# A change to a kernel

A Trainium2 kernel in Tile for eight cores. Each change is traced through the code before it is run; then its result is given, and at the end why.

## The inputs

From the reference program:

~~~python
D_MODEL = 2048
BATCH = 1
SEQ = 512
DEPTH = 1
D_A = D_MODEL // 2
HEAD_SIZE = 64
N_HEADS_A = D_A // HEAD_SIZE
LORA_W = 64
LORA_A = 64
D_B = D_MODEL // 2
CONV_GROUPS = 16
CONV_WIDTH = 3
N_BRANCH = 2
RMS_EPS = 1e-6
GN_EPS = 64e-5
COLS_A = 3 * D_A + LORA_W + LORA_A
OFF_ZA = COLS_A
OFF_B = OFF_ZA + D_A
OFF_GATE = OFF_B + 4 * D_B
N_IN = OFF_GATE + N_BRANCH * D_MODEL
kernel_name = "hybrid_rwkv7_shortconv_gated_merge"
_drawn_inputs = setup_float32
def setup_float32(seed: int = 0) -> dict:
    key = jax.random.key(0)
    ks = jax.random.split(key, 24)
    L, D = DEPTH, D_MODEL
    nrm = lambda k, s, sc: jax.random.normal(k, s, jnp.float32) * sc
    return {
        "x": nrm(ks[0], (BATCH, SEQ, D), 1.0),
        "c": nrm(ks[1], (BATCH, D), 1.0),
        "ada_w": nrm(ks[2], (L, D, 3 * D), 0.5 * D ** -0.5),
        "ada_b": nrm(ks[3], (L, 3 * D), 0.01),
        "pre_gain": 1.0 + nrm(ks[4], (L, D), 0.05),
        "post_gain": 1.0 + nrm(ks[5], (L, D), 0.05),
        "w_in": nrm(ks[6], (L, D, N_IN), D ** -0.5),
        "mu_shift": jax.random.uniform(ks[7], (L, COLS_A), jnp.float32),
        "w0": nrm(ks[8], (L, D_A), 1.0),
        "w2": nrm(ks[9], (L, LORA_W, D_A), 0.5 * LORA_W ** -0.5),
        "a0": nrm(ks[10], (L, D_A), 0.5),
        "a2": nrm(ks[11], (L, LORA_A, D_A), 0.5 * LORA_A ** -0.5),
        "k_k": 0.85 + nrm(ks[12], (L, D_A), 0.05),
        "k_a": 1.0 + nrm(ks[13], (L, D_A), 0.05),
        "r_k": nrm(ks[14], (L, N_HEADS_A, HEAD_SIZE), 0.1),
        "lnx_gain": 1.0 + nrm(ks[15], (L, D_A), 0.05),
        "lnx_bias": nrm(ks[16], (L, D_A), 0.01),
        "conv_w": nrm(ks[17], (L, CONV_WIDTH, D_B), CONV_WIDTH ** -0.5),
        "p_a": nrm(ks[18], (L, D_A, D), D_A ** -0.5),
        "p_b": nrm(ks[19], (L, D_B, D), D_B ** -0.5),
        "w_out": nrm(ks[20], (L, D, D), D ** -0.5),
    }
def setup_float32(seed=0):
    import zlib
    import numpy as np
    out = dict(_drawn_inputs(seed))
    spreads = {}
    factors = {'ada_b': 4.421,
     'post_gain': 3.69,
     'w2': 3.985,
     'k_k': 36.959,
     'k_a': 4.656,
     'lnx_gain': 6.495,
     'lnx_bias': 51.062}
    for name, (base, spread) in spreads.items():
        noise = np.random.default_rng([zlib.crc32(name.encode()), seed]).standard_normal(out[name].shape)
        drawn = base * np.exp(spread * noise) if base else spread * noise
        out[name] = __import__('jax').numpy.asarray(drawn.astype(out[name].dtype))
    for name, factor in factors.items():
        out[name] = (out[name] * factor).astype(out[name].dtype)
    return out
def setup_inputs():
    return {k: jnp.asarray(v).astype(jnp.bfloat16) for k, v in setup_float32(0).items()}
~~~

## The kernel

This version passes the check below.

~~~python
import concourse.bass as bass
from concourse import mybir
BF = mybir.dt.bfloat16
F32 = mybir.dt.float32
ALU = mybir.AluOpType
ACT = mybir.ActivationFunctionType
AX = mybir.AxisListType
KAP = 0.6065306597126334
ALL = ("core_a", "core_b", "hbm")
G = [list(range(8))]
def input_shard_spec():
    s1 = (None, ALL)
    return {
        "x": (None, None, ALL),
        "pre_gain": s1, "post_gain": s1,
        "w0": s1, "a0": s1, "k_k": s1, "k_a": s1,
        "lnx_gain": s1, "lnx_bias": s1,
        "r_k": (None, ALL, None),
        "w2": (None, None, ALL), "a2": (None, None, ALL),
        "conv_w": (None, None, ALL),
        "p_a": (None, None, ALL), "p_b": (None, None, ALL), "w_out": (None, None, ALL),
    }
def kernel(tc, ins, outs):
    nc = tc.nc
    out = outs[0]
    V, S, P, T = nc.vector, nc.scalar, nc.gpsimd, nc.tensor
    pid = nc.sync.partition_id()
    pidv = nc.vector.partition_id()
    with tc.sbuf_pool(name="sb", bufs=1) as sb, \
         tc.sbuf_pool(name="rf", bufs=11) as rf, \
         tc.sbuf_pool(name="rb", bufs=7) as rb, \
         tc.sbuf_pool(name="cj", bufs=4) as cj, \
         tc.psum_pool(name="pj", bufs=3) as pj, \
         tc.psum_pool(name="sc", bufs=4) as sc, \
         tc.psum_pool(name="sm", bufs=1) as sm, \
         tc.sbuf_pool(name="mr", bufs=2) as mr:
        def t_(shape, dt, name):
            return sb.tile(shape, dt, name=name)
        def f_(name):
            return rf.tile([128, 512], F32, name=name, tag="rf")
        def b_(name):
            return rb.tile([128, 512], BF, name=name, tag="rb")
        TAGS = {"P1": "ta", "P8": "ta", "N4t": "ta", "X3": "ta", "T1": "tb", "T4": "tb", "X1": "tb",
                "T2": "tc", "TD": "tc", "X2": "tc", "P2": "td", "NN": "td", "P4": "te", "N2": "te"}
        def c_(shape, dt, name):
            return cj.tile(shape, dt, name=name, tag=TAGS.get(name[:-1], name[:-1]))
        def pjt():
            return pj.tile([128, 512], F32, name="pjt")
        def sct(shape):
            return sc.tile(shape, F32, name="sct")
        def smt(shape):
            return sm.tile(shape, F32, name="smt")
        def after(a, b):
            tc.add_manual_dep(a.ins, b.ins.name, mybir.DependencyInfo(mybir.DependencyClass.NoSync, mybir.DependencyReason.SCHED_ONLY), reason="queue order")
            return a
        SY = nc.sync
        wv = ins["w_in"].rearrange("l (ko p) n -> p (l ko) n", p=128)
        av = ins["ada_w"].rearrange("l (ko p) n -> p (l ko) n", p=128)
        mu, ab = ins["mu_shift"], ins["ada_b"]
        crow = t_([16, 128], BF, "crow")
        arow = t_([10, 128], BF, "arow")
        prow = t_([14, 128], BF, "prow")
        xs = t_([128, 4, 256], BF, "xs")
        ada = sb.tile([128, 2, 16, 256], BF, name="ada", tag="big1")
        l2 = t_([128, 128], BF, "l2")
        S.dma_start(out=xs[:], in_=ins["x"].rearrange("b (j p) d -> p (b j) d", p=128))
        SY.dma_start(out=crow[:], in_=ins["c"].rearrange("b (k p) -> (b k) p", p=128))
        def adal(q, k0, k1):
            return SY.dma_start(out=ada[:, q, k0:k1], in_=av[:, k0:k1, bass.ds(pid * 256 + q * 2048, 256)])
        adal(1, 0, 8)
        adal(0, 0, 8)
        for q in range(3):
            SY.dma_start(out=arow[4 + 2 * q:6 + 2 * q, :], in_=ab[:, bass.ds(pid * 256 + q * 2048, 256)].rearrange("l (i p) -> (l i) p", p=128))
        SY.dma_start(out=arow[0:2, :], in_=ins["pre_gain"].rearrange("l (i p) -> (l i) p", p=128))
        SY.dma_start(out=arow[2:4, :], in_=ins["post_gain"].rearrange("l (i p) -> (l i) p", p=128))
        SY.dma_start(out=prow[7:10, :], in_=mu[:, 0:3072].rearrange("l (s c) -> (l s) c", s=3)[:, bass.ds(pid * 128, 128)])
        warm = t_([128, 1], F32, "warm")
        V.memset(warm[:], 0.0)
        S.activation(warm[:], warm[:], ACT.Tanh)
        W = {}
        gate = [None]
        wlk = sb.tile([128, 4, 16, 128], BF, name="wlk", tag="big3")
        def gated(d):
            if gate[0] is not None:
                tc.add_manual_dep(d.ins, gate[0].ins.name, mybir.DependencyInfo(mybir.DependencyClass.Sync, mybir.DependencyReason.DATA), reason="after gather")
        def ld(o, i):
            gated(SY.dma_start(out=o, in_=i))
        def wload(name, off, n, dst=None, dyn=True):
            W[name] = t_([128, 16, n], BF, "w_" + name) if dst is None else dst
            for kh in range(2):
                ks = slice(kh * 8, kh * 8 + 8)
                ld(W[name][:, ks, :], wv[:, ks, bass.ds(pid * n + off, n)] if dyn else wv[:, ks, off:off + n])
        mhalf = t_([128, 8], F32, "mhalf")
        P.memset(mhalf[:], -0.5)
        def rpow(o, i):
            return P.tensor_tensor(out=o, in0=i, in1=mhalf[:, 0:i.shape[-1]], op=ALU.pow)
        tab = t_([128, 8], F32, "tab")
        V.memset(tab[:], 1.0)
        V.memset(tab[:, 0:1], 0.0)
        ones = t_([128, 128], BF, "ones")
        V.memset(ones[:], 1.0)
        def sel(o, i, pat, op, base, cm):
            P.affine_select(out=o, in_=i, pattern=pat, compare_op=op, fill=0.0, base=base, channel_multiplier=cm)
        ident = t_([128, 128], BF, "ident")
        sel(ident[:], ones[:], [[-1, 128]], ALU.is_equal, 0, 1)
        for i, n in enumerate(["w0", "a0", "k_k", "k_a"]):
            P.dma_start(out=prow[i:i + 1, :], in_=ins[n][:, :])
        P.dma_start(out=prow[4:5, :], in_=ins["r_k"].rearrange("l h n -> l (h n)"))
        one5 = t_([128, 512], BF, "one5")
        V.memset(one5[:], 1.0)
        par = t_([128, 64], F32, "par")
        pr = lambda i: par[:, i:i + 1]
        pp = smt([128, 16])
        T.matmul(pp[:], lhsT=crow[:], rhs=ident[0:16, 0:16], start=True, stop=True)
        cth = t_([128, 16], F32, "cth")
        S.activation(cth[:], pp[:], ACT.Tanh, scale=0.5)
        chalf = t_([128, 16], F32, "chalf")
        V.tensor_scalar(out=chalf[:], in0=pp[:], scalar1=0.5, scalar2=None, op0=ALU.mult)
        cact = t_([128, 16], BF, "cact")
        V.scalar_tensor_tensor(out=cact[:], in0=cth[:], scalar=1.0, in1=chalf[:], op0=ALU.add, op1=ALU.mult)
        mU = t_([128, 2, 256], BF, "mU")
        sel(mU[:, 1, 0:128], ones[:], [[1, 128]], ALU.is_gt, 0, -1)
        sel(mU[:, 1, 128:256], ones[:], [[1, 128]], ALU.is_ge, 0, -1)
        mL = t_([128, 128], BF, "mL")
        sel(mL[:], ones[:], [[-1, 128]], ALU.is_gt, 0, 1)
        def blockmask(o, i, b):
            n = 128 // b
            sel(o, i, [[-b, n], [0, b]], ALU.is_ge, 0, 1)
            sel(o, o, [[b, n], [0, b]], ALU.is_ge, b - 1, -1)
        b16 = t_([128, 8, 16], BF, "b16")
        blockmask(b16[:], ones[:].rearrange("p (n b) -> p n b", b=16), 16)
        b16f = b16[:].rearrange("p n b -> p (n b)")
        b64 = t_([128, 2, 64], BF, "b64")
        blockmask(b64[:], ones[:].rearrange("p (n b) -> p n b", b=64), 64)
        b64f = b64[:].rearrange("p n b -> p (n b)")
        class Gather:
            def __init__(self, dsts):
                self.dsts = dsts
                self.cm = tc.collective(replica_groups=G, shared_outs=dsts, sems=len(dsts))
                self.cc = self.cm.__enter__()
                self.n = 0
            def __call__(self, dst, src):
                cc, sem = self.cc, self.cc.sems[self.n]
                self.n += 1
                inc = cc.remote_dma_broadcast_einops(dst, src, remote_sem=sem, repeat="R p f -> S p R f")
                cc.wait_inc(sem, inc, acquire=[dst])
                if self.n == len(self.dsts):
                    self.cm.__exit__(None, None, None)
        def ss_finish(g, tag):
            n = g.shape[-1]
            tot = t_([128, n], F32, "sst" + tag)
            V.tensor_reduce(out=tot[:], in_=g[:].rearrange("p r f -> p f r"), axis=AX.X, op=ALU.add)
            last = V.tensor_scalar(out=tot[:], in0=tot[:], scalar1=1.0 / 2048, scalar2=1e-6, op0=ALU.mult, op1=ALU.add)
            rs = t_([128, n], F32, "ssr" + tag)
            return rs, last, rpow(rs[:], tot[:])
        ssx = t_([128, 4], F32, "ssx")
        junk = t_([128, 256], BF, "junk")
        for j in (0, 2):
            S.activation(junk[:], xs[:, j], ACT.Square, accum_out=ssx[:, j:j + 1])
        junk2 = t_([128, 256], BF, "junk2")
        for j in (1, 3):
            gate[0] = V.scalar_tensor_tensor(out=junk2[:], in0=xs[:, j], scalar=1.0, in1=xs[:, j], op0=ALU.mult, op1=ALU.mult, accum_out=ssx[:, j:j + 1])
        for q, k0, k1 in ((1, 8, 16), (0, 8, 14), (0, 14, 16)):
            gated(adal(q, k0, k1))
        wload("l", 3072, 128, wlk[:, 0], False)
        hflat = sb.tile([128, 8200], BF, name="hT", tag="big2")
        hT = [hflat[:, 8 + 4096 * i:8 + 4096 * i + 4096].rearrange("p (r t) -> p r t", r=8) for i in range(2)]
        hTp = [hflat[:, 7 + 4096 * i:7 + 4096 * i + 4096].rearrange("p (r t) -> p r t", r=8) for i in range(2)]
        P.memset(hflat[:, 0:8], 0.0)
        ssg = t_([128, 8, 4], F32, "ssgx")
        lg = t_([128, 8, 64], BF, "lg")
        ag = Gather([ssg[:], hT[0], hT[1], lg[:]])
        ag(ssg[:], ssx[:])
        rsx, epsx, powx = ss_finish(ssg, "x")
        dg = t_([128, 4, 128], BF, "dg")
        for j in range(4):
            V.tensor_scalar(out=dg[:, j], in0=ident[:], scalar1=rsx[:, j:j + 1], scalar2=None, op0=ALU.mult)
        pp1 = smt([128, 10])
        T.matmul(pp1[:], lhsT=arow[:], rhs=ident[0:10, 0:10], start=True, stop=True)
        apar = t_([128, 10], F32, "apar")
        V.tensor_copy(apar[:], pp1[:])
        xps = [pj.tile([128, 2, 256], F32, name="pjt") for _ in range(2)]
        for j in range(4):
            for i in range(2):
                lastx = T.matmul(xps[j // 2][:, i, (j % 2) * 128:(j % 2) * 128 + 128], lhsT=xs[:, j, i * 128:(i + 1) * 128], rhs=dg[:, j], start=True, stop=True)
        mod = smt([128, 4])
        first = True
        for q, k0, k1 in ((1, 0, 8), (0, 0, 8), (1, 8, 16), (0, 8, 14), (0, 14, 16)):
                for i in range(2):
                    for k in range(k0, k1):
                        c = 2 * q + i
                        T.matmul(mod[:, c:c + 1], lhsT=ada[:, q, k, i * 128:(i + 1) * 128], rhs=cact[:, k:k + 1],
                                 start=first, stop=(k == 15), skip_group_check=True)
                        first = False
        modb = t_([128, 4], F32, "modb")
        after(V.tensor_add(modb[:], mod[:], apar[:, 4:8]), epsx)
        V.scalar_tensor_tensor(out=modb[:, 2:4], in0=modb[:, 2:4], scalar=1.0, in1=apar[:, 0:2], op0=ALU.add, op1=ALU.mult)
        hm = sb.tile([128, 2, 512], BF, name="hm", tag="hmm")
        for i in range(2):
            S.activation(hm[:, i, 0:256], xps[0][:, i], ACT.Identity, scale=modb[:, 2 + i:3 + i], bias=modb[:, i:i + 1])
            gate[0] = V.tensor_scalar(out=hm[:, i, 256:512], in0=xps[1][:, i], scalar1=modb[:, 2 + i:3 + i], scalar2=modb[:, i:i + 1], op0=ALU.mult, op1=ALU.add)
        for i in range(2):
            ag(hT[i], hm[:, i])
        wload("k", 1024, 128, wlk[:, 1])
        P.dma_start(out=prow[5:6, :], in_=ins["lnx_gain"][:, :])
        P.dma_start(out=prow[6:7, :], in_=ins["lnx_bias"][:, :])
        P.dma_start(out=prow[10:11, :], in_=mu[:, 3072:3200])
        P.dma_start(out=prow[11:14, :], in_=ins["conv_w"].rearrange("l w c -> (l w) c"))
        trig = ag.cc.triggers[-1]
        after(P.dma_start(out=l2[0:64, :], in_=ins["w2"].rearrange("l k c -> (l k) c")), trig)
        after(P.dma_start(out=l2[64:128, :], in_=ins["a2"].rearrange("l k c -> (l k) c")), trig)
        after(P.tensor_mul(mU[:, 0, 0:128], mU[:, 1, 0:128], b16f), trig)
        after(P.tensor_copy(mU[:, 0, 128:256], mU[:, 1, 128:256]), trig)
        mL2 = t_([128, 2, 128], BF, "mL2")
        after(P.tensor_mul(mL2[:, 0], mL[:], b16f), trig)
        after(P.tensor_sub(mL2[:, 1], mL[:], mL2[:, 0]), trig)
        b2 = t_([128, 2], BF, "b2")
        after(P.tensor_copy(b2[:], b64[:, :, 0]), trig)
        b2f = t_([128, 2], F32, "b2f")
        after(P.tensor_copy(b2f[:], b64[:, :, 0]), trig)
        pp2 = smt([128, 14])
        after(T.matmul(pp2[:], lhsT=prow[:], rhs=ident[0:14, 0:14], start=True, stop=True), lastx)
        par = t_([128, 14], F32, "par")
        after(V.tensor_copy(par[:], pp2[:]), gate[0])
        pr = lambda i: par[:, i:i + 1]
        dv = t_([128, 12], F32, "dv")
        V.tensor_scalar(out=dv[:, 0:4], in0=par[:, 7:11], scalar1=-1.0, scalar2=1.0, op0=ALU.mult, op1=ALU.add)
        V.tensor_scalar(out=dv[:, 4:6], in0=par[:, 0:2], scalar1=0.5, scalar2=None, op0=ALU.mult)
        V.tensor_scalar(out=dv[:, 6:7], in0=pr(3), scalar1=0.5, scalar2=None, op0=ALU.mult)
        V.tensor_scalar(out=dv[:, 7:8], in0=pr(3), scalar1=-0.5, scalar2=1.0, op0=ALU.mult, op1=ALU.add)
        V.tensor_scalar(out=dv[:, 8:11], in0=par[:, 4:7], scalar1=0.25, scalar2=None, op0=ALU.mult)
        rkm = t_([128, 128], BF, "rkm")
        V.tensor_scalar(out=rkm[:], in0=b64f, scalar1=dv[:, 8:9], scalar2=None, op0=ALU.mult)
        def proj(name, c0=0, t0=0, n=512, behind=None):
            ps = pj.tile([128, n], F32, name="pjt")
            q = 0
            for i in range(2):
                for r in range(8):
                    mm_ = T.matmul(ps[:], lhsT=W[name][:, 2 * r + i, c0:c0 + 128], rhs=hT[i][:, r, t0:t0 + n], start=(q == 0), stop=(q == 15))
                    if q == 0 and behind is not None:
                        after(mm_, behind)
                    q += 1
            return ps
        def shifted(name, mi, ps=None, new=f_):
            if ps is None:
                ps = proj(name)
            tmp = f_("tmp_" + name)
            S.activation(tmp[:], ps[:], ACT.Identity, scale=dv[:, mi:mi + 1])
            o = new("sh_" + name)
            V.tensor_copy(o[:, 0:1], tmp[:, 0:1])
            V.scalar_tensor_tensor(out=o[:, 1:512], in0=ps[:, 0:511], scalar=pr(7 + mi), in1=tmp[:, 1:512], op0=ALU.mult, op1=ALU.add)
            return o
        r4 = lambda ap: ap.rearrange("p (j t) -> p j t", j=4)
        hl = sb.tile([128, 1040], BF, name="hl", tag="xr")[:].rearrange("p (i r t) -> p i r t", i=2, r=8)
        for i in range(2):
            V.tensor_scalar(out=hl[:, i, :, 0:1], in0=hTp[i][:, :, bass.ds(pidv * 64, 1)], scalar1=tab[:, bass.ds(pidv, 1)], scalar2=None, op0=ALU.mult)
            V.tensor_copy(hl[:, i, :, 1:65], hT[i][:, :, bass.ds(pidv * 64, 64)])
        psl = smt([128, 65])
        def keep_clock(n, behind):
            ps = sct([128, 512])
            for _ in range(n):
                behind = after(T.matmul(ps[:], lhsT=ident[:], rhs=xs[:, 0:2], start=True, stop=True), behind)
            return behind
        for i in range(2):
            if i:
                keep_clock(7, lastl)
            for r in range(8):
                lastl = T.matmul(psl[:], lhsT=W["l"][:, 2 * r + i, :], rhs=hl[:, i, r], start=(i + r == 0), stop=(i + r == 8))
        ltm = t_([128, 64], F32, "ltm")
        S.activation(ltm[:], psl[:, 1:65], ACT.Identity, scale=dv[:, 3:4])
        lmy = t_([128, 64], BF, "lmy")
        V.scalar_tensor_tensor(out=lmy[:], in0=psl[:, 0:64], scalar=pr(10), in1=ltm[:], op0=ALU.mult, op1=ALU.add)
        gate[0] = S.activation(lmy[0:64], lmy[0:64], ACT.Tanh)
        wload("r", 0, 128, wlk[:, 2])
        wload("v", 2048, 128, wlk[:, 3])
        OB = 4224
        wload("cg", OB + 1024, 128)
        wload("hb", OB + 2048, 128)
        wload("zb", OB + 3072, 128)
        wload("bg", OB, 128)
        wload("za", 3200, 128)
        adg = sb.tile([128, 16, 256], BF, name="adg", tag="w2")
        ld(adg[:], av[:, :, bass.ds(pid * 256 + 4096, 256)])
        wload("gb", 8320 + 2048, 256)
        wload("ga", 8320, 256)
        pb_w = t_([128, 8, 256], BF, "pb_w")
        ld(pb_w[:], ins["p_b"].rearrange("l (k p) n -> p (l k) n", p=128))
        pa_w = t_([128, 8, 256], BF, "pa_w")
        ld(pa_w[:], ins["p_a"].rearrange("l (k p) n -> p (l k) n", p=128))
        wo = sb.tile([128, 16, 256], BF, name="wo", tag="w2")
        ld(wo[:], ins["w_out"].rearrange("l (k p) n -> p (l k) n", p=128))
        ag(lg[:], lmy[:])
        lgf = lg[:].rearrange("p r t -> p (r t)")
        psz = sct([128, 512])
        lastl = keep_clock(4, lastl)
        after(T.matmul(psz[:], lhsT=l2[0:64], rhs=lgf[0:64], start=True, stop=True), lastl)
        thw = f_("thw")
        S.activation(thw[:], psz[:], ACT.Tanh, scale=0.5, bias=dv[:, 4:5])
        psa = sct([128, 512])
        lasta = T.matmul(psa[:], lhsT=l2[64:128], rhs=lgf[64:128], start=True, stop=True)
        tha = f_("tha")
        S.activation(tha[:], psa[:], ACT.Tanh, scale=0.5, bias=dv[:, 5:6])
        E = t_([128, 513], F32, "E")
        P.memset(E[:, 0:1], 0.0)
        V.tensor_tensor_scan(out=E[:, 1:513], data0=thw[:], data1=one5[:], initial=0.0, op0=ALU.add, op1=ALU.add)
        mid = E[:, 64:513:128]
        midb = mid.unsqueeze(2).to_broadcast([128, 4, 128])
        Fm = f_("Fm")
        V.tensor_tensor(out=r4(Fm[:]), in0=r4(E[:, 1:513]), in1=midb, op=ALU.subtract)
        Fp = f_("Fp")
        P.tensor_tensor(out=r4(Fp[:]), in0=r4(E[:, 0:512]), in1=midb, op=ALU.subtract)
        xneg = f_("xneg")
        S.activation(xneg[:], Fm[:], ACT.Exp, scale=KAP / 2)
        xprv = f_("xprv")
        S.activation(xprv[:], Fp[:], ACT.Exp, scale=-KAP / 2)
        xpos = f_("xpos")
        S.activation(xpos[:], Fm[:], ACT.Exp, scale=-KAP / 2)
        dl = t_([128, 4], F32, "dl")
        V.tensor_sub(dl[:, 0:3], E[:, 192:513:128], E[:, 64:448:128])
        S.activation(dl[:, 0:3], dl[:, 0:3], ACT.Exp, scale=-KAP / 2)
        psk = proj("k", behind=lasta)
        kx = shifted("k", 1, psk)
        ksq = b_("ksq")
        S.activation(ksq[:], kx[:], ACT.Square, scale=pr(2))
        kr = f_("kr")
        S.activation(kr[:], kx[:], ACT.Identity, scale=pr(2))
        pn = smt([128, 4, 2])
        for j in range(4):
            T.matmul(pn[:, j], lhsT=ksq[:, j * 128:(j + 1) * 128], rhs=b2[:], start=True, stop=True)
        rn8 = t_([128, 8], F32, "rn8")
        V.tensor_scalar(out=rn8[:], in0=pn[:].rearrange("p a b -> p (a b)"), scalar1=1e-24, scalar2=None, op0=ALU.max)
        rnb = t_([128, 8], BF, "rnb")
        rpow(rnb[:], rn8[:])
        rnx = b_("rnx")
        V.tensor_copy(rnx[:].rearrange("p (a c) -> p a c", c=64), rnb[:].unsqueeze(2).to_broadcast([128, 8, 64]))
        rn = sct([128, 512])
        for j in range(4):
            T.matmul(rn[:, j * 128:(j + 1) * 128], lhsT=rnx[:, j * 128:(j + 1) * 128], rhs=ident[:], start=True, stop=True)
        kk = f_("kk")
        V.tensor_mul(kk[:], kr[:], rn[:])
        AR = t_([128, 4, 2, 128], BF, "AR")
        V.scalar_tensor_tensor(out=AR[:, :, 0, :], in0=r4(kk[:]), scalar=-0.5, in1=r4(xprv[:]), op0=ALU.mult, op1=ALU.mult)
        bb = f_("bb")
        V.scalar_tensor_tensor(out=bb[:], in0=tha[:], scalar=1.0, in1=kk[:], op0=ALU.add, op1=ALU.mult)
        Bc = b_("Bc")
        V.tensor_mul(Bc[:], bb[:], xneg[:])
        fac = f_("fac")
        S.activation(fac[:], tha[:], ACT.Identity, scale=dv[:, 6:7], bias=dv[:, 7:8])
        k2 = f_("k2")
        V.tensor_mul(k2[:], kx[:], fac[:])
        Kc = b_("Kc")
        V.tensor_mul(Kc[:], k2[:], xneg[:])
        Bp = t_([128, 4, 2, 128], BF, "Bp")
        Kp = t_([128, 4, 2, 128], BF, "Kp")
        for h in range(2):
            S.activation(Bp[:, :, h, :], r4(Bc[:]), ACT.Identity, scale=b2f[:, h:h + 1])
            S.activation(Kp[:, :, h, :], r4(Kc[:]), ACT.Identity, scale=b2f[:, h:h + 1])
        rx = shifted("r", 0)
        V.tensor_mul(AR[:, :, 1, :], r4(rx[:]), r4(xpos[:]))
        vb = shifted("v", 2, None, b_)
        rkb = b_("rkb")
        P.tensor_mul(rkb[:], rx[:], k2[:])
        pbn = smt([128, 512])
        T.matmul(pbn[:], lhsT=rkm[:], rhs=rkb[:], start=True, stop=True)
        bonT = t_([128, 512], BF, "bonT")
        V.tensor_tensor(out=bonT[:], in0=pbn[:], in1=vb[:], op=ALU.mult)
        ident2 = ident[:].unsqueeze(1).to_broadcast([128, 2, 128])
        Xq = {}
        def scan_tile(j):
            n = lambda s: s + str(j)
            js = slice(j * 128, (j + 1) * 128)
            X0 = c_([128, 2, 128], BF, n("X0"))
            tk = t_([128, 3, 128], BF, n("tk"))
            pt = sct([128, 4, 128])
            T.matmul(pt[:, 0], lhsT=AR[:, j, 0, :], rhs=ident[:], start=True, stop=True)
            T.matmul(pt[:, 1], lhsT=Bc[:, js], rhs=ident[:], start=True, stop=True)
            T.matmul(pt[:, 2], lhsT=Kc[:, js], rhs=ident[:], start=True, stop=True)
            T.matmul(pt[:, 3], lhsT=vb[:, js], rhs=ident[:], start=True, stop=True)
            S.copy(tk[:], pt[:, 1:4])
            S.copy(X0[:, :, 0:64], pt[:, 0].rearrange("p (h c) -> p h c", h=2))
            yield
            MX = t_([128, 2, 2, 256], BF, n("MX"))
            MB, MK = MX[:, :, 0], MX[:, :, 1]
            ARj = AR[:, j].rearrange("p a t -> p (a t)")
            for h in range(2):
                pm = sct([128, 2, 256])
                T.matmul(pm[:, 0], lhsT=Bp[:, j, h], rhs=ARj, start=True, stop=True)
                T.matmul(pm[:, 1], lhsT=Kp[:, j, h], rhs=ARj, start=True, stop=True)
                V.tensor_tensor(out=MX[:, h], in0=pm[:], in1=mU[:], op=ALU.mult)
            yield
            PM = c_([128, 2, 2, 128], BF, n("PM"))
            p3 = sct([128, 1, 2, 128])
            T.matmul(p3[:].rearrange("p a h t -> p (a h t)"), lhsT=AR[:, j, 0, :], rhs=Bp[:, j].rearrange("p h t -> p (h t)"), start=True, stop=True)
            V.tensor_tensor(out=PM[:], in0=p3[:].to_broadcast([128, 2, 2, 128]), in1=mL2[:].unsqueeze(2).to_broadcast([128, 2, 2, 128]), op=ALU.mult)
            P1, Mo = PM[:, 0], PM[:, 1]
            P1t = MB[:, :, 0:128]
            yield
            p4 = sct([128, 2, 64])
            for h in range(2):
                T.matmul(p4[:, h], lhsT=MK[:, h, 0:128], rhs=tk[:, 2, 64 * h:64 * h + 64], start=True, stop=True)
            S.copy(X0[:, :, 64:128], p4[:])
            yield
            T1 = c_([128, 2, 128], BF, n("T1"))
            V.tensor_tensor(out=T1[:], in0=P1t, in1=ident2, op=ALU.add)
            def square(Pn, Pt, nm, eng):
                ps = sct([128, 2, 2, 128])
                for h in range(2):
                    T.matmul(ps[:, 0, h], lhsT=Pt[:, h], rhs=Pn[:, h], start=True, stop=True)
                    T.matmul(ps[:, 1, h], lhsT=Pn[:, h], rhs=Pt[:, h], start=True, stop=True)
                o = c_([128, 2, 2, 128], BF, n(nm))
                (S.copy if eng == 0 else V.tensor_copy)(o[:], ps[:])
                return o[:, 0], o[:, 1]
            def one(L, R, nm, eng, addT=None):
                ps = sct([128, 2, R.shape[-1]])
                for h in range(2):
                    T.matmul(ps[:, h], lhsT=L[:, h], rhs=R[:, h], start=True, stop=True)
                o = c_([128, 2, R.shape[-1]], BF, n(nm))
                if addT is not None:
                    V.tensor_tensor(out=o[:], in0=ps[:], in1=addT, op=ALU.add)
                else:
                    (S.copy if eng == 0 else V.tensor_copy)(o[:], ps[:])
                return o[:]
            P2, P2t = square(P1, P1t, "P2", 0)
            yield
            P4, P4t = square(P2, P2t, "P4", 0)
            yield
            T2 = one(P2, T1[:], "T2", 1, T1[:])
            yield
            P8 = one(P4t, P4, "P8", 0)
            yield
            T4 = one(P4, T2, "T4", 1, T2)
            yield
            TD = one(P8, T4, "TD", 1, T4)
            yield
            ps = sct([128, 2, 2, 128])
            for h in range(2):
                T.matmul(ps[:, 0, h], lhsT=TD[:, h], rhs=Mo[:, h], start=True, stop=True)
                T.matmul(ps[:, 1, h], lhsT=Mo[:, h], rhs=TD[:, h], start=True, stop=True)
            NN = c_([128, 2, 2, 128], BF, n("NN"))
            S.copy(NN[:], ps[:])
            N1, N1t = NN[:, 0], NN[:, 1]
            yield
            N2, N2t = square(N1, N1t, "N2", 0)
            yield
            N4t = one(N2, N2t, "N4t", 0)
            yield
            X1 = one(TD, X0[:], "X1", 1)
            yield
            X2 = one(N4t, X1, "X2", 1, X1)
            yield
            X3 = one(N2t, X2, "X3", 1, X2)
            yield
            ps = sct([128, 2, 128])
            for h in range(2):
                T.matmul(ps[:, h], lhsT=N1t[:, h], rhs=X3[:, h], start=True, stop=True)
            Xf = t_([128, 2, 2, 64], BF, n("Xf"))
            V.tensor_tensor(out=Xf[:].rearrange("p a h c -> p h a c"), in0=ps[:].rearrange("p h (a c) -> p h a c", a=2), in1=X3.rearrange("p h (a c) -> p h a c", a=2), op=ALU.add)
            yield
            pg = sct([128, 128])
            T.matmul(pg[:], lhsT=Xf[:, 0].rearrange("p h c -> p (h c)"), rhs=tk[:, 0], start=True, stop=True)
            Gt = t_([128, 128], BF, n("Gt"))
            V.tensor_tensor(out=Gt[:], in0=pg[:], in1=b64f, op=ALU.mult)
            yield
            pq = sct([128, 128])
            for h in range(2):
                T.matmul(pq[64 * h:64 * h + 64], lhsT=Xf[:, 0, h], rhs=MB[:, h, 128:256], start=True, stop=True)
            Qt = t_([128, 128], BF, n("Qt"))
            V.tensor_tensor(out=Qt[:], in0=pq[:], in1=AR[:, j, 1, :], op=ALU.add)
            Xq[j] = (Xf, Gt, Qt, MB, MK, tk)
        gens = [scan_tile(j) for j in range(4)]
        live = list(gens)
        while live:
            for g in list(live):
                try:
                    next(g)
                except StopIteration:
                    live.remove(g)
        yt = []
        Sm = None
        for j in range(4):
            Xf, Gt, Qt, MB, MK, tk = Xq[j]
            py = sct([128, 128])
            for h in range(2):
                hs = slice(64 * h, 64 * h + 64)
                T.matmul(py[:, hs], lhsT=MK[:, h, 128:256], rhs=tk[:, 2, hs], start=(h == 0), stop=False, skip_group_check=True)
                T.matmul(py[:, hs], lhsT=MB[:, h, 128:256], rhs=Xf[:, 1, h], start=False, stop=(j == 0 and h == 1), skip_group_check=True)
            if j > 0:
                T.matmul(py[:], lhsT=Qt[:], rhs=Sm[:], start=False, stop=True, skip_group_check=True)
            st6 = c_([128, 2, 6], F32, "st%d" % j)
            mv = t_([128, 2, 2], F32, "mv%d" % j)
            for h in range(2):
                V.bn_stats(out=st6[:, h], in_=py[:, 64 * h:64 * h + 64])
                V.bn_aggr(out=mv[:, h], in_=st6[:, h])
            V.tensor_scalar(out=mv[:, :, 1], in0=mv[:, :, 1], scalar1=64e-5, scalar2=None, op0=ALU.add)
            rv = t_([128, 2], F32, "rv%d" % j)
            rpow(rv[:], mv[:, :, 1])
            yn = t_([128, 128], BF, "yn%d" % j)
            nm = t_([128, 2], F32, "nm%d" % j)
            V.scalar_tensor_tensor(out=nm[:], in0=mv[:, :, 0], scalar=-1.0, in1=rv[:], op0=ALU.mult, op1=ALU.mult)
            for h in range(2):
                hs = slice(64 * h, 64 * h + 64)
                S.activation(yn[:, hs], py[:, hs], ACT.Identity, scale=rv[:, h:h + 1], bias=nm[:, h:h + 1])
            yt.append(yn)
            if j < 3:
                pS = sct([128, 128])
                T.matmul(pS[:], lhsT=tk[:, 0], rhs=Xf[:, 1].rearrange("p h c -> p (h c)"), start=True, stop=False)
                T.matmul(pS[:], lhsT=tk[:, 1], rhs=tk[:, 2], start=False, stop=(j == 0))
                if j > 0:
                    T.matmul(pS[:], lhsT=ident[:], rhs=Sm[:], start=False, stop=False)
                    T.matmul(pS[:], lhsT=Gt[:], rhs=Sm[:], start=False, stop=True)
                Sm = t_([128, 128], BF, "Sm%d" % j)
                V.scalar_tensor_tensor(out=Sm[:], in0=pS[:], scalar=dl[:, j:j + 1], in1=b64f, op0=ALU.mult, op1=ALU.mult)
        PIECES = [(0, 128), (128, 128), (256, 128), (384, 128)]
        u = t_([128, 514], F32, "u")
        P.memset(u[:, 0:2], 0.0)
        ygt = sb.tile([128, 8, 1024], BF, name="ygt", tag="big1")
        mgt = sb.tile([128, 8, 1024], BF, name="mgt", tag="big3")
        mmt = sb.tile([128, 1024], BF, name="mmt", tag="hmm")
        os_ = t_([128, 4, 256], F32, "os")
        sso = t_([128, 4], F32, "sso")
        def silu2(name, t0, n):
            ps = proj(name, 0, t0, n)
            th = f_("th_" + name)
            S.activation(th[:, 0:n], ps[:], ACT.Tanh, scale=0.5)
            o = b_("si_" + name)
            V.scalar_tensor_tensor(out=o[:, 0:n], in0=th[:, 0:n], scalar=1.0, in1=ps[:], op0=ALU.add, op1=ALU.mult)
            return o
        gp = t_([128, 256], F32, "gp")
        def gate_row():
            pgt = smt([128, 2])
            for i in range(2):
                for k in range(16):
                    T.matmul(pgt[:, i:i + 1], lhsT=adg[:, k, i * 128:(i + 1) * 128], rhs=cact[:, k:k + 1], start=(i + k == 0), stop=(k == 15), skip_group_check=True)
            gch = t_([128, 2], F32, "gch")
            V.tensor_add(gch[:], pgt[:], apar[:, 8:10])
            V.tensor_mul(gch[:], gch[:], apar[:, 2:4])
            gd = t_([128, 2, 128], BF, "gd")
            for i in range(2):
                V.tensor_scalar(out=gd[:, i], in0=ident[:], scalar1=gch[:, i:i + 1], scalar2=None, op0=ALU.mult)
            pgp = smt([128, 256])
            T.matmul(pgp[:], lhsT=ones[:], rhs=gd[:].rearrange("p i c -> p (i c)"), start=True, stop=True)
            S.copy(gp[:], pgp[:])
        def conv(t0, n):
            pcg = proj("cg", 0, t0, n)
            cg = f_("cg")
            S.copy(cg[:, 0:n], pcg[:])
            phb = proj("hb", 0, t0, n)
            V.tensor_mul(u[:, 2 + t0:2 + t0 + n], phb[:], cg[:, 0:n])
            c1 = f_("c1")
            S.activation(c1[:, 0:n], u[:, 2 + t0:2 + t0 + n], ACT.Identity, scale=pr(13))
            V.scalar_tensor_tensor(out=c1[:, 0:n], in0=u[:, 1 + t0:1 + t0 + n], scalar=pr(12), in1=c1[:, 0:n], op0=ALU.mult, op1=ALU.add)
            V.scalar_tensor_tensor(out=c1[:, 0:n], in0=u[:, t0:t0 + n], scalar=pr(11), in1=c1[:, 0:n], op0=ALU.mult, op1=ALU.add)
            zb = silu2("zb", t0, n)
            pbg = proj("bg", 0, t0, n)
            V.scalar_tensor_tensor(out=c1[:, 0:n], in0=c1[:, 0:n], scalar=0.25, in1=pbg[:], op0=ALU.mult, op1=ALU.mult)
            yms = []
            for p0, pn in PIECES:
                ym = t_([128, 2, pn], BF, "ym%d" % p0)
                V.tensor_mul(ym[:, 1], c1[:, p0:p0 + pn], zb[:, p0:p0 + pn])
                yms.append(ym)
            return yms, silu2("za", t0, n)
        def ya(t0, n, ym, za):
            pc = sct([128, n])
            for j in range(t0 // 128, (t0 + n) // 128):
                T.matmul(pc[:, j * 128 - t0:(j + 1) * 128 - t0], lhsT=yt[j][:], rhs=ident[:], start=True, stop=True)
            yw = mr.tile([128, n], F32, name="yw", tag="mt")
            V.scalar_tensor_tensor(out=yw[:], in0=pc[:], scalar=dv[:, 9:10], in1=bonT[:, t0:t0 + n], op0=ALU.mult, op1=ALU.add)
            V.scalar_tensor_tensor(out=ym[:, 0], in0=yw[:], scalar=dv[:, 10:11], in1=za[:, t0:t0 + n], op0=ALU.add, op1=ALU.mult)
            yg = ygt[:, :, 2 * t0:2 * t0 + 2 * n]
            agt(yg, ym[:].rearrange("p a t -> p (a t)"))
        def gates(t0, n):
            th = []
            for g in ("gb", "ga"):
                th.append([])
                for i in range(2):
                    ps = proj(g, i * 128, t0, n)
                    tg = t_([128, n], BF, "tg_%s%d_%d" % (g, i, t0))
                    S.activation(tg[:], ps[:], ACT.Tanh, scale=0.5)
                    th[-1].append(tg)
            return th
        def merge(t0, n, th, o):
            mm = mmt[:, 2 * t0:2 * t0 + 2 * n]
            for i in range(2):
                parts = []
                for a, wt, g in ((1, pb_w, th[0][i]), (0, pa_w, th[1][i])):
                    ps = sct([128, n])
                    for r in range(8):
                        T.matmul(ps[:], lhsT=wt[:, r, i * 128:(i + 1) * 128], rhs=ygt[:, r, 2 * t0 + a * n:2 * t0 + (a + 1) * n], start=(r == 0), stop=(r == 7))
                    tmp = mr.tile([128, n], F32, name="mt%d" % a, tag="mt")
                    V.scalar_tensor_tensor(out=tmp[:, 0:n], in0=g[:, o:o + n], scalar=1.0, in1=ps[:], op0=ALU.add, op1=ALU.mult)
                    parts.append(tmp)
                V.tensor_add(mm[:, i * n:(i + 1) * n], parts[0][:, 0:n], parts[1][:, 0:n])
            agt(mgt[:, :, 2 * t0:2 * t0 + 2 * n], mm)
        def outp(j):
            ps = sct([128, 256])
            p0, pn = [p for p in PIECES if p[0] <= j * 128 < p[0] + p[1]][0]
            for k in range(16):
                r, i = k // 2, k % 2
                c = 2 * p0 + i * pn + j * 128 - p0
                T.matmul(ps[:], lhsT=mgt[:, r, c:c + 128], rhs=wo[:, k], start=(k == 0), stop=(k == 15))
            S.activation(junk[:], ps[:], ACT.Square, accum_out=sso[:, j:j + 1])
            return ps
        def gated_o(j, ps):
            return V.tensor_tensor(out=os_[:, j], in0=ps[:], in1=gp[:], op=ALU.mult)
        res = sb.tile([128, 1040], BF, name="res", tag="xr")[:, 0:1024].rearrange("p (j c) -> p j c", j=4)
        rg = sb.tile([128, 8200], BF, name="rg", tag="big2")[:, 8:8200].rearrange("p (r f) -> p r f", r=8)
        FIN = [(0, 1), (1, 2), (2, 3), (3, 4)]
        def send_ss(f):
            j0, j1 = FIN[f]
            agf(sgs[f][:], sso[:, j0:j1])
        def rstd(f):
            return ss_finish(sgs[f], "o%d" % f)[0]
        def finish(f, rso):
            j0, j1 = FIN[f]
            for j in range(j0, j1):
                last = V.scalar_tensor_tensor(out=res[:, j], in0=os_[:, j], scalar=rso[:, j - j0:j - j0 + 1], in1=xs[:, j], op0=ALU.mult, op1=ALU.add)
            agf(rg[:, :, j0 * 256:j1 * 256], res[:, j0:j1].rearrange("p j c -> p (j c)"))
            for j in range(j0, j1):
                SY.dma_start(out=out[0, j * 128:(j + 1) * 128, :].rearrange("p (r c) -> p r c", r=8), in_=rg[:, :, j * 256:(j + 1) * 256])
            return last
        agt = Gather([t[:, :, 2 * t0:2 * t0 + 2 * n] for t in (ygt, mgt) for t0, n in PIECES])
        yms, za = conv(0, 512)
        th0 = gates(0, 256)
        gate_row()
        for (t0, n), ym in zip(PIECES, yms):
            ya(t0, n, ym, za)
        th1 = gates(256, 256)
        sgs = [t_([128, 8, b - a], F32, "ssg%d" % a) for a, b in FIN]
        rgs = [rg[:, :, a * 256:b * 256] for a, b in FIN]
        merge(0, 128, th0, 0)
        merge(128, 128, th0, 128)
        merge(256, 128, th1, 0)
        po = outp(0)
        gated_o(0, po)
        merge(384, 128, th1, 128)
        agf = Gather([t[:] for t in sgs] + rgs)
        send_ss(0)
        po = outp(1)
        gated_o(1, po)
        r0 = rstd(0)
        send_ss(1)
        po = outp(2)
        last = finish(0, r0)
        after(gated_o(2, po), last)
        r1 = rstd(1)
        send_ss(2)
        po = outp(3)
        last = finish(1, r1)
        after(gated_o(3, po), last)
        r2 = rstd(2)
        send_ss(3)
        finish(2, r2)
        finish(3, rstd(3))
~~~

## The check

Each version is built for the chip and then run in the instruction-level simulator with its race detector on. The run must end, and the outputs must be finite and agree with the reference within bounds. A version can fail by a data race, a semaphore race, a deadlock, NaN or inf, wrong values, a read of memory that it has not written, or a refusal by the build. The simulator fills memory that was never written with NaN and refuses most reads of bytes that still belong to an earlier tile. Tile gives a tile its slot at its first write; tiles of one tag take their slots in the order in which the code first writes them, while other ready work may be reordered; a deadlock over slots is found when the kernel is built.

## Change 1, to the kernel above

~~~diff
--- before.py
+++ after.py
@@ -25,7 +25,6 @@
     out = outs[0]
     V, S, P, T = nc.vector, nc.scalar, nc.gpsimd, nc.tensor
     pid = nc.sync.partition_id()
-    pidv = nc.vector.partition_id()
     with tc.sbuf_pool(name="sb", bufs=1) as sb, \
          tc.sbuf_pool(name="rf", bufs=11) as rf, \
          tc.sbuf_pool(name="rb", bufs=7) as rb, \
@@ -94,9 +93,6 @@
         P.memset(mhalf[:], -0.5)
         def rpow(o, i):
             return P.tensor_tensor(out=o, in0=i, in1=mhalf[:, 0:i.shape[-1]], op=ALU.pow)
-        tab = t_([128, 8], F32, "tab")
-        V.memset(tab[:], 1.0)
-        V.memset(tab[:, 0:1], 0.0)
         ones = t_([128, 128], BF, "ones")
         V.memset(ones[:], 1.0)
         def sel(o, i, pat, op, base, cm):
@@ -139,10 +135,10 @@
                 self.cm = tc.collective(replica_groups=G, shared_outs=dsts, sems=len(dsts))
                 self.cc = self.cm.__enter__()
                 self.n = 0
-            def __call__(self, dst, src):
+            def __call__(self, dst, src, **pattern):
                 cc, sem = self.cc, self.cc.sems[self.n]
                 self.n += 1
-                inc = cc.remote_dma_broadcast_einops(dst, src, remote_sem=sem, repeat="R p f -> S p R f")
+                inc = cc.remote_dma_broadcast_einops(dst, src, remote_sem=sem, **(pattern or {"repeat": "R p f -> S p R f"}))
                 cc.wait_inc(sem, inc, acquire=[dst])
                 if self.n == len(self.dsts):
                     self.cm.__exit__(None, None, None)
@@ -162,17 +158,18 @@
             gate[0] = V.scalar_tensor_tensor(out=junk2[:], in0=xs[:, j], scalar=1.0, in1=xs[:, j], op0=ALU.mult, op1=ALU.mult, accum_out=ssx[:, j:j + 1])
         for q, k0, k1 in ((1, 8, 16), (0, 8, 14), (0, 14, 16)):
             gated(adal(q, k0, k1))
-        wload("l", 3072, 128, wlk[:, 0], False)
-        hflat = sb.tile([128, 8200], BF, name="hT", tag="big2")
-        hT = [hflat[:, 8 + 4096 * i:8 + 4096 * i + 4096].rearrange("p (r t) -> p r t", r=8) for i in range(2)]
-        hTp = [hflat[:, 7 + 4096 * i:7 + 4096 * i + 4096].rearrange("p (r t) -> p r t", r=8) for i in range(2)]
-        P.memset(hflat[:, 0:8], 0.0)
+        wl = t_([128, 2, 128], BF, "wl")
+        ld(wl[:], wv[:, bass.ds(pid * 2, 2), 3072:3200])
+        wload("k", 1024, 128, wlk[:, 1])
+        hTt = sb.tile([128, 2, 8, 512], BF, name="hT", tag="big2")
+        hT = [hTt[:, i] for i in range(2)]
         ssg = t_([128, 8, 4], F32, "ssgx")
+        lpg = t_([128, 8, 65], BF, "lpg")
         lg = t_([128, 8, 64], BF, "lg")
-        ag = Gather([ssg[:], hT[0], hT[1], lg[:]])
+        ag = Gather([ssg[:], hT[0], lpg[:], hT[1], lg[:]])
         ag(ssg[:], ssx[:])
         rsx, epsx, powx = ss_finish(ssg, "x")
-        dg = t_([128, 4, 128], BF, "dg")
+        dg = sb.tile([128, 1040], BF, name="dg", tag="xr")[:, 0:512].rearrange("p (j c) -> p j c", j=4)
         for j in range(4):
             V.tensor_scalar(out=dg[:, j], in0=ident[:], scalar1=rsx[:, j:j + 1], scalar2=None, op0=ALU.mult)
         pp1 = smt([128, 10])
@@ -199,13 +196,16 @@
         for i in range(2):
             S.activation(hm[:, i, 0:256], xps[0][:, i], ACT.Identity, scale=modb[:, 2 + i:3 + i], bias=modb[:, i:i + 1])
             gate[0] = V.tensor_scalar(out=hm[:, i, 256:512], in0=xps[1][:, i], scalar1=modb[:, 2 + i:3 + i], scalar2=modb[:, i:i + 1], op0=ALU.mult, op1=ALU.add)
+        pl = smt([128, 512])
         for i in range(2):
-            ag(hT[i], hm[:, i])
-        wload("k", 1024, 128, wlk[:, 1])
-        P.dma_start(out=prow[5:6, :], in_=ins["lnx_gain"][:, :])
-        P.dma_start(out=prow[6:7, :], in_=ins["lnx_bias"][:, :])
-        P.dma_start(out=prow[10:11, :], in_=mu[:, 3072:3200])
-        P.dma_start(out=prow[11:14, :], in_=ins["conv_w"].rearrange("l w c -> (l w) c"))
+            T.matmul(pl[:], lhsT=wl[:, i], rhs=hm[:, i], start=(i == 0), stop=(i == 1))
+        lpart = t_([128, 8, 65], BF, "lpart")
+        V.memset(lpart[:, 0, 0:1], 0.0)
+        S.copy(lpart[:, :, 1:65], pl[:].rearrange("p (q t) -> p q t", q=8))
+        V.tensor_copy(lpart[:, 1:8, 0], pl[:, 63:511:64])
+        ag(hT[0], hm[:, 0])
+        ag(lpg[:], lpart[:], rearrange="R p S f -> S p R f")
+        ag(hT[1], hm[:, 1])
         trig = ag.cc.triggers[-1]
         after(P.dma_start(out=l2[0:64, :], in_=ins["w2"].rearrange("l k c -> (l k) c")), trig)
         after(P.dma_start(out=l2[64:128, :], in_=ins["a2"].rearrange("l k c -> (l k) c")), trig)
@@ -231,19 +231,18 @@
         V.tensor_scalar(out=dv[:, 8:11], in0=par[:, 4:7], scalar1=0.25, scalar2=None, op0=ALU.mult)
         rkm = t_([128, 128], BF, "rkm")
         V.tensor_scalar(out=rkm[:], in0=b64f, scalar1=dv[:, 8:9], scalar2=None, op0=ALU.mult)
-        def proj(name, c0=0, t0=0, n=512, behind=None):
+        def proj(name, c0=0, t0=0, n=512, behind=None, halves=False):
             ps = pj.tile([128, n], F32, name="pjt")
-            q = 0
-            for i in range(2):
-                for r in range(8):
-                    mm_ = T.matmul(ps[:], lhsT=W[name][:, 2 * r + i, c0:c0 + 128], rhs=hT[i][:, r, t0:t0 + n], start=(q == 0), stop=(q == 15))
-                    if q == 0 and behind is not None:
-                        after(mm_, behind)
-                    q += 1
+            order = [(r, i) for i in range(2) for r in range(8)] if halves else [(r, i) for r in range(8) for i in range(2)]
+            for q, (r, i) in enumerate(order):
+                mm_ = T.matmul(ps[:], lhsT=W[name][:, 2 * r + i, c0:c0 + 128], rhs=hT[i][:, r, t0:t0 + n], start=(q == 0), stop=(q == 15))
+                if q == 0 and behind is not None:
+                    after(mm_, behind)
+            proj.last = mm_
             return ps
-        def shifted(name, mi, ps=None, new=f_):
+        def shifted(name, mi, ps=None, new=f_, behind=None):
             if ps is None:
-                ps = proj(name)
+                ps = proj(name, behind=behind)
             tmp = f_("tmp_" + name)
             S.activation(tmp[:], ps[:], ACT.Identity, scale=dv[:, mi:mi + 1])
             o = new("sh_" + name)
@@ -251,21 +250,8 @@
             V.scalar_tensor_tensor(out=o[:, 1:512], in0=ps[:, 0:511], scalar=pr(7 + mi), in1=tmp[:, 1:512], op0=ALU.mult, op1=ALU.add)
             return o
         r4 = lambda ap: ap.rearrange("p (j t) -> p j t", j=4)
-        hl = sb.tile([128, 1040], BF, name="hl", tag="xr")[:].rearrange("p (i r t) -> p i r t", i=2, r=8)
-        for i in range(2):
-            V.tensor_scalar(out=hl[:, i, :, 0:1], in0=hTp[i][:, :, bass.ds(pidv * 64, 1)], scalar1=tab[:, bass.ds(pidv, 1)], scalar2=None, op0=ALU.mult)
-            V.tensor_copy(hl[:, i, :, 1:65], hT[i][:, :, bass.ds(pidv * 64, 64)])
-        psl = smt([128, 65])
-        def keep_clock(n, behind):
-            ps = sct([128, 512])
-            for _ in range(n):
-                behind = after(T.matmul(ps[:], lhsT=ident[:], rhs=xs[:, 0:2], start=True, stop=True), behind)
-            return behind
-        for i in range(2):
-            if i:
-                keep_clock(7, lastl)
-            for r in range(8):
-                lastl = T.matmul(psl[:], lhsT=W["l"][:, 2 * r + i, :], rhs=hl[:, i, r], start=(i + r == 0), stop=(i + r == 8))
+        psl = t_([128, 65], F32, "psl")
+        V.tensor_reduce(out=psl[:], in_=lpg[:].rearrange("p s t -> p t s"), axis=AX.X, op=ALU.add)
         ltm = t_([128, 64], F32, "ltm")
         S.activation(ltm[:], psl[:, 1:65], ACT.Identity, scale=dv[:, 3:4])
         lmy = t_([128, 64], BF, "lmy")
@@ -274,10 +260,11 @@
         wload("r", 0, 128, wlk[:, 2])
         wload("v", 2048, 128, wlk[:, 3])
         OB = 4224
-        wload("cg", OB + 1024, 128)
-        wload("hb", OB + 2048, 128)
-        wload("zb", OB + 3072, 128)
-        wload("bg", OB, 128)
+        wc = sb.tile([128, 4, 16, 128], BF, name="wc", tag="wc")
+        wload("cg", OB + 1024, 128, wc[:, 0])
+        wload("hb", OB + 2048, 128, wc[:, 1])
+        wload("zb", OB + 3072, 128, wc[:, 2])
+        wload("bg", OB, 128, wc[:, 3])
         wload("za", 3200, 128)
         adg = sb.tile([128, 16, 256], BF, name="adg", tag="w2")
         ld(adg[:], av[:, :, bass.ds(pid * 256 + 4096, 256)])
@@ -291,9 +278,9 @@
         ld(wo[:], ins["w_out"].rearrange("l (k p) n -> p (l k) n", p=128))
         ag(lg[:], lmy[:])
         lgf = lg[:].rearrange("p r t -> p (r t)")
+        psk = proj("k", halves=True)
         psz = sct([128, 512])
-        lastl = keep_clock(4, lastl)
-        after(T.matmul(psz[:], lhsT=l2[0:64], rhs=lgf[0:64], start=True, stop=True), lastl)
+        after(T.matmul(psz[:], lhsT=l2[0:64], rhs=lgf[0:64], start=True, stop=True), proj.last)
         thw = f_("thw")
         S.activation(thw[:], psz[:], ACT.Tanh, scale=0.5, bias=dv[:, 4:5])
         psa = sct([128, 512])
@@ -318,7 +305,6 @@
         dl = t_([128, 4], F32, "dl")
         V.tensor_sub(dl[:, 0:3], E[:, 192:513:128], E[:, 64:448:128])
         S.activation(dl[:, 0:3], dl[:, 0:3], ACT.Exp, scale=-KAP / 2)
-        psk = proj("k", behind=lasta)
         kx = shifted("k", 1, psk)
         ksq = b_("ksq")
         S.activation(ksq[:], kx[:], ACT.Square, scale=pr(2))
@@ -355,7 +341,7 @@
         for h in range(2):
             S.activation(Bp[:, :, h, :], r4(Bc[:]), ACT.Identity, scale=b2f[:, h:h + 1])
             S.activation(Kp[:, :, h, :], r4(Kc[:]), ACT.Identity, scale=b2f[:, h:h + 1])
-        rx = shifted("r", 0)
+        rx = shifted("r", 0, behind=lasta)
         V.tensor_mul(AR[:, :, 1, :], r4(rx[:]), r4(xpos[:]))
         vb = shifted("v", 2, None, b_)
         rkb = b_("rkb")
@@ -603,51 +589,50 @@
         def gated_o(j, ps):
             return V.tensor_tensor(out=os_[:, j], in0=ps[:], in1=gp[:], op=ALU.mult)
         res = sb.tile([128, 1040], BF, name="res", tag="xr")[:, 0:1024].rearrange("p (j c) -> p j c", j=4)
-        rg = sb.tile([128, 8200], BF, name="rg", tag="big2")[:, 8:8200].rearrange("p (r f) -> p r f", r=8)
+        rg = sb.tile([128, 8, 1024], BF, name="rg", tag="wc")
         FIN = [(0, 1), (1, 2), (2, 3), (3, 4)]
         def send_ss(f):
             j0, j1 = FIN[f]
-            agf(sgs[f][:], sso[:, j0:j1])
+            agt(sgs[f][:], sso[:, j0:j1])
         def rstd(f):
             return ss_finish(sgs[f], "o%d" % f)[0]
         def finish(f, rso):
             j0, j1 = FIN[f]
             for j in range(j0, j1):
                 last = V.scalar_tensor_tensor(out=res[:, j], in0=os_[:, j], scalar=rso[:, j - j0:j - j0 + 1], in1=xs[:, j], op0=ALU.mult, op1=ALU.add)
-            agf(rg[:, :, j0 * 256:j1 * 256], res[:, j0:j1].rearrange("p j c -> p (j c)"))
+            agt(rg[:, :, j0 * 256:j1 * 256], res[:, j0:j1].rearrange("p j c -> p (j c)"))
             for j in range(j0, j1):
                 SY.dma_start(out=out[0, j * 128:(j + 1) * 128, :].rearrange("p (r c) -> p r c", r=8), in_=rg[:, :, j * 256:(j + 1) * 256])
             return last
-        agt = Gather([t[:, :, 2 * t0:2 * t0 + 2 * n] for t in (ygt, mgt) for t0, n in PIECES])
+        sgs = [t_([128, 8, b - a], F32, "ssg%d" % a) for a, b in FIN]
+        rgs = [rg[:, :, a * 256:b * 256] for a, b in FIN]
+        agt = Gather([t[:, :, 2 * t0:2 * t0 + 2 * n] for t in (ygt, mgt) for t0, n in PIECES] + [t[:] for t in sgs] + rgs)
         yms, za = conv(0, 512)
         th0 = gates(0, 256)
         gate_row()
         for (t0, n), ym in zip(PIECES, yms):
             ya(t0, n, ym, za)
         th1 = gates(256, 256)
-        sgs = [t_([128, 8, b - a], F32, "ssg%d" % a) for a, b in FIN]
-        rgs = [rg[:, :, a * 256:b * 256] for a, b in FIN]
         merge(0, 128, th0, 0)
         merge(128, 128, th0, 128)
         merge(256, 128, th1, 0)
         po = outp(0)
         gated_o(0, po)
+        send_ss(0)
         merge(384, 128, th1, 128)
-        agf = Gather([t[:] for t in sgs] + rgs)
-        send_ss(0)
+        r0 = rstd(0)
         po = outp(1)
         gated_o(1, po)
-        r0 = rstd(0)
+        finish(0, r0)
         send_ss(1)
+        r1 = rstd(1)
         po = outp(2)
-        last = finish(0, r0)
-        after(gated_o(2, po), last)
-        r1 = rstd(1)
+        gated_o(2, po)
         send_ss(2)
+        last = finish(1, r1)
+        r2 = rstd(2)
         po = outp(3)
-        last = finish(1, r1)
         after(gated_o(3, po), last)
-        r2 = rstd(2)
         send_ss(3)
         finish(2, r2)
         finish(3, rstd(3))
~~~

### Trace

1. The diff in order.
- `pidv`, `tab` and its two memsets are removed.
- `Gather.__call__` gains `**pattern`.
- `wload("l", ...)` becomes tile `wl` [128,2,128]. `wload("k")` moves up. `hflat`/`hTp` become `hTt` on tag "big2". New `lpg` [128,8,65]. The first Gather now has five destinations.
- `dg` moves to tag "xr".
- New PSUM tile `pl`, new SBUF tile `lpart`, and the sends are reordered. The same hunk deletes four `P.dma_start` into `prow`.
- `proj` gets `halves` and `proj.last`; `shifted` gets `behind`.
- `hl`, the `psl` matmuls and `keep_clock` give way to a `tensor_reduce`.
- `cg/hb/zb/bg` share `wc`, whose tag `rg` reuses.
- The "k" projection moves ahead of `psz`.
- One Gather `agt` with 16 semaphores replaces `agt` and `agf`; the tail is reordered.

2. Are removed names still used? `pidv` and `tab` were read only in the `hl` lines, which are gone. `lastl` was read by `keep_clock` and `psz`; `psz` now takes `proj.last`, set by the `proj("k", halves=True)` call just before. `lasta` is defined at `psa`, before `shifted("r", 0, behind=lasta)`. `W["l"]` has no reader left.

3. Is the split projection arithmetically right? `x` is sharded into 256 columns per core, so core c owns K blocks 2c and 2c+1, and `wv[:, bass.ds(pid * 2, 2), 3072:3200]` fetches those. `pl` sums `wl[:, i]` against `hm[:, i]` for i = 0, 1: 512 fp32, one bank. `lpart[:, q, 1:65]` takes columns 64q to 64q+63. The predecessor column for q = 1..7 is `pl[:, 63:511:64]`, i.e. 63, 127, ..., 447: seven elements into `lpart[:, 1:8, 0]`. Slot q = 0 gets the memset zero. By its pattern text, "R p S f -> S p R f" sends slot S to core S, which stores it under R. Reducing `lpg` "p t s" over s gives [128,65], and `psl[:, 1:65]` with `psl[:, 0:64]` are the current and previous tokens. The builder code for that pattern is not printed.

4. Engine legality: the copies out of `pl` are ScalarE and VectorE reads of PSUM into SBUF, and `psl` is fp32 in SBUF. GpSimd touches no PSUM here. The "sm" pool has one slot: `mod` is last read by `modb`, before `hm`, which `pl` needs; `pp2` follows `pl` in code order and takes the slot after the two copies. That order has no cycle.

5. Does `dg` on "xr" collide with `res`? `dg` is last read by the `xps` matmuls; `res` is first written in `finish(0, r0)`. Tile orders the reuse by release, so this holds.

6. `rg` shares a slot with `wc`, yet `agt` is opened with `rgs` before `conv` reads `wc`. Can the claim of `rg` wait on `conv` while `conv` waits on the claim? `conv` reads `hT`, weights, `u` and `par`; none comes from `agt`, and it issues no GpSimd instruction that could sit behind a ready signal. So `conv` can run first and free `wc`. The internals of `tc.collective` are not printed, so the claim's exact time stays open, but the printed dependencies form no cycle.

7. Space, in bytes per partition with 32-byte padding.
- Tags big1, big2, big3, wc: 65536. xr, hmm, w2: 12320. `w_za`, `w_gb`, `w_ga`, `pb_w`, `pa_w`: 28672. `crow`, `arow`, `prow`, `xs`, `l2`: 3072. Subtotal 109600.
- Remaining "sb" tiles, including `wl` 512, `lpg` 1056, `lpart` 1056, `psl` 288, `MX` 8192, `tk` 3072, AR/Bp/Kp 6144, `os_` 4096 and tg 4096: 51552. So "sb" is 161152.
- rf 22528, rb 7168, cj 20736, mr 1024. Total 212608.

The Trainium skill's SBUF page gives about 208 KiB usable, 212992 bytes. It fits with only a few hundred bytes to spare, so moving `dg` onto "xr" mattered.

8. Who now writes `prow`? The tile is [14,128].
- `prow[7:10]`: SY load of `mu`, kept.
- `prow[i:i + 1]` for i = 0..3: the P loop, kept.
- `prow[4:5]`: `r_k`, kept.
- Row 5 (`lnx_gain`), row 6 (`lnx_bias`), row 10 (`mu[:, 3072:3200]`) and rows 11 to 13 (`conv_w`): their four `P.dma_start` lines carry a minus sign.

Do they reappear with a plus? The plus lines of that hunk are `pl`, the matmul, `lpart`, the memset, two copies and three `ag` calls: nine added, six removed, matching `-199,13 +196,16`. The next header, `-231 +231`, matches the running offset, so nothing was inserted between hunks. No later hunk writes `prow`. Six of fourteen rows have no writer.

9. Is that memory read? `T.matmul(pp2[:], lhsT=prow[:], rhs=ident[0:14, 0:14], ...)` is unchanged and takes all 14 partitions. Nothing memsets `prow`, and its tag is its own, so no earlier tile filled those bytes; they hold the simulator's NaN fill. The identity does not isolate them: each output is a sum over k = 0..13 of `prow[k, c] * ident[k, m]`, and NaN times 0 is NaN. All of `pp2` would be NaN, then `par`, `dv` and `rkm`, and through `ltm` (scale `dv[:, 3:4]`) the gathered `lmy`.

10. Does anything rescue it? `pr(5)` and `pr(6)` feed `dv[:, 8:11]`, `pr(10)` feeds `lmy`, and `pr(11)` to `pr(13)` feed `conv`; all come from `par`, copied from `pp2`. No other load of `lnx_gain`, `lnx_bias` or `conv_w` exists. Ordering cannot help, since there is no write to order.

11. The reordered tail, briefly: `rstd(0)` follows `send_ss(0)`, and each later pair keeps that order. `res` and `rg` pieces stay disjoint per f. Sixteen destinations meet sixteen calls: 4 `ya`, 4 `merge`, 4 `send_ss`, 4 `finish`. Nothing there precedes the `prow` read.

12. Weighing: the unwritten rows are read on every schedule and every core, ahead of the recurrent branch. The tight space sum, the unseen rearrange pattern and the `rg` claim are only possible faults. NaN is the consequence of the unwritten read, so the read itself is expected to be the first failure, with NaN reporting as the nearest alternative.

Verdict before the run: it reads memory that it has not written, or goes out of bounds (chance of passing: 3 in 100).

### Result

The version read memory that it had not written, or went out of bounds.

~~~text
concourse.bass_interp.WorkerFailure: Worker process crashed during simulation: 1 (exit code 1), 2 (exit code 1), 3 (exit code 1), 4 (exit code 1), 5 (exit code 1), 6 (exit code 1), 7 (exit code 1), 8 (exit code 1)
Worker 1 raised RuntimeError: Attempt to read data for sbuf tensor prow_122 (id: 8) accessed memory that's partially uninitialized
(The other workers' errors are in this exception's `raised`, and on stderr.)
~~~

## Trying a fix

Steps 8 and 9 found it: tile prow (prow_122 in the message) is "partially uninitialized" because change 1 deletes the writers of rows 5, 6 and 10 to 13, while pp2's matmul reads all 14. The four loads must return, ahead of that read; their old place serves.

~~~diff
--- before.py
+++ after.py
@@ -207,4 +207,8 @@
         ag(lpg[:], lpart[:], rearrange="R p S f -> S p R f")
         ag(hT[1], hm[:, 1])
+        P.dma_start(out=prow[5:6, :], in_=ins["lnx_gain"][:, :])
+        P.dma_start(out=prow[6:7, :], in_=ins["lnx_bias"][:, :])
+        P.dma_start(out=prow[10:11, :], in_=mu[:, 3072:3200])
+        P.dma_start(out=prow[11:14, :], in_=ins["conv_w"].rearrange("l w c -> (l w) c"))
         trig = ag.cc.triggers[-1]
         after(P.dma_start(out=l2[0:64, :], in_=ins["w2"].rearrange("l k c -> (l k) c")), trig)
~~~

The four loads fill 1 + 1 + 1 + 3 rows; with rows 0 to 4 and 7 to 9 already loaded, all 14 have a writer before the pp2 matmul. No tile is added, so the space total stays at 212608 bytes. The run may now reach faults that the crash hid: the slot exchange between wc and rg inside the single Gather, or the sliced push into lpg. Their printed dependencies show no cycle and the expected layout, so a pass is likely. Chance of passing: 87 in 100.

The patched version passed the check.

The pass confirms that the missing loads were what stopped the run; the patched version was not run on a chip. The patch cures the fault: the values now arrive. It adds no tile and keeps the split projection, the shared `wc` slot and the single Gather, giving up only the deletion of the four loads. No other tile shown lost a writer that it still needs.

## Why change 1 failed

The rule that decides: a plain matmul such as `pp2`'s may not read bytes that nothing has written; the check lists a read of unwritten memory among the ways a version can fail. The passing kernel held the deleted loads ahead of `pp2` in code order, so Tile made the matmul wait for them.

A chip would be harmed (not run). By the code, those parameters reach the core nowhere else, so six columns of `par` would come from leftover bytes.

The trace in hindsight. Step 8 decided it, by listing who writes each `prow` row, and step 9 by following the unwritten rows into the `pp2` matmul. Both hold.

The recounts hold too: nine lines added and six removed in that hunk, 51552 and 161152 bytes for "sb", 212608 in all.

Step 3 left the builder's handling of `rearrange="R p S f -> S p R f"` open, and step 6 the moment at which `rg` claims its slot, both on code not printed. The patched version keeps both and passes, so in the simulator neither fails. The NaN spread in step 9 was not run, as the read itself was refused.

To carry over. When a change moves or deletes writes to a tile, list the surviving writer of all the bytes that each remaining reader takes; in a packed tile, go row by row.
